# A change to a kernel

A Trainium2 kernel in Tile. Each change is traced through the code before it is run; then its result is given, and at the end why.

## The inputs

From the reference program:

~~~python
D_MODEL = 2048
BATCH = 1
SEQ = 512
DEPTH = 1
CHUNK = 64
PLE_DIM = 256
EPS = 1e-6
ATT_HEAD_DIM = 64
ATT_WIDTH = D_MODEL // 2
ATT_HEADS = ATT_WIDTH // ATT_HEAD_DIM
BAND_CHUNKS = 9
MAX_REL_DIST = 256
GLA_HEADS = 4
GLA_WIDTH = D_MODEL // 2
GLA_DV = GLA_WIDTH // GLA_HEADS
GLA_KEY_WIDTH = GLA_WIDTH // 2
GLA_DK = GLA_KEY_WIDTH // GLA_HEADS
GLA_GATE_RANK = 16
GLA_GATE_TAU = 16.0
MIX_WIDTH = ATT_WIDTH + GLA_WIDTH
IN_SPLITS = (ATT_WIDTH, ATT_WIDTH, ATT_WIDTH,
             GLA_KEY_WIDTH, GLA_KEY_WIDTH,
             GLA_WIDTH, GLA_WIDTH,
             GLA_GATE_RANK)
IN_PROJ_WIDTH = sum(IN_SPLITS)
D_FF = 5632
CONV_WIDTH = 3
kernel_name = "hybrid_chunked_attn_gla_convffn_ple"
_drawn_inputs = setup_inputs
def setup_inputs(seed: int = 0) -> dict:
    key = jax.random.key(seed)
    ks = jax.random.split(key, 20)
    f32 = jnp.float32
    def nrm(k, shape, scale):
        return jax.random.normal(k, shape, f32) * scale
    def gain(k, shape):
        return 1.0 + 0.05 * jax.random.normal(k, shape, f32)
    return {
        "x": nrm(ks[0], (BATCH, SEQ, D_MODEL), 1.0),
        "p": nrm(ks[1], (DEPTH, BATCH, SEQ, PLE_DIM), 1.0),
        "norm_mix_w": gain(ks[2], (DEPTH, D_MODEL)),
        "w_in": nrm(ks[3], (DEPTH, D_MODEL, IN_PROJ_WIDTH), D_MODEL ** -0.5),
        "att_rel_bias": nrm(ks[4], (DEPTH, ATT_HEADS, 2 * MAX_REL_DIST + 1), 0.3),
        "w_gla_gate_up": nrm(ks[5], (DEPTH, GLA_GATE_RANK, GLA_KEY_WIDTH), GLA_GATE_RANK ** -0.5),
        "b_gla_gate": nrm(ks[6], (DEPTH, GLA_KEY_WIDTH), 0.5),
        "gla_norm_w": gain(ks[7], (DEPTH, GLA_DV)),
        "w_out": nrm(ks[8], (DEPTH, MIX_WIDTH, D_MODEL), MIX_WIDTH ** -0.5),
        "norm_ffn_w": gain(ks[9], (DEPTH, D_MODEL)),
        "w_ffn_up": nrm(ks[10], (DEPTH, D_MODEL, 2 * D_FF), D_MODEL ** -0.5),
        "w_ffn_conv": nrm(ks[11], (DEPTH, CONV_WIDTH, 2 * D_FF), CONV_WIDTH ** -0.5),
        "b_ffn_conv": nrm(ks[12], (DEPTH, 2 * D_FF), 0.02),
        "w_ffn_down": nrm(ks[13], (DEPTH, D_FF, D_MODEL), D_FF ** -0.5),
        "norm_ple_w": gain(ks[14], (DEPTH, D_MODEL)),
        "w_ple_gate": nrm(ks[15], (DEPTH, D_MODEL, D_MODEL), D_MODEL ** -0.5),
        "w_ple_proj": nrm(ks[16], (DEPTH, PLE_DIM, D_MODEL), PLE_DIM ** -0.5),
        "final_norm_w": gain(ks[17], (D_MODEL,)),
    }
def setup_inputs(seed=0):
    import zlib
    import numpy as np
    out = dict(_drawn_inputs(seed))
    spreads = {}
    factors = {'gla_norm_w': 2.707, 'b_ffn_conv': 4.21, 'norm_ple_w': 21.289, 'att_rel_bias': 3.219}
    for name, (base, spread) in spreads.items():
        noise = np.random.default_rng([zlib.crc32(name.encode()), seed]).standard_normal(out[name].shape)
        drawn = base * np.exp(spread * noise) if base else spread * noise
        out[name] = __import__('jax').numpy.asarray(drawn.astype(out[name].dtype))
    for name, factor in factors.items():
        out[name] = (out[name] * factor).astype(out[name].dtype)
    return out
~~~

## The kernel

This version passes the check below. Parts that the changes do not touch are left out, as marked.

~~~python
from contextlib import ExitStack
import concourse.bass as bass
import concourse.tile as tile
from concourse import mybir
from concourse.masks import make_identity
from concourse._compat import with_exitstack
F32 = mybir.dt.float32
F32R = mybir.dt.float32r
I32 = mybir.dt.int32
AF = mybir.ActivationFunctionType
ALU = mybir.AluOpType
P = 128
T = 512
D = 2048
KD = D // P
# ... lines 16 to 37 left out
def encoder_block(ctx: ExitStack, tc: tile.TileContext, A, out):
    nc = tc.nc
    PSUM = bass.MemoryType.PSUM
    cp = ctx.enter_context(tc.tile_pool(name="const", bufs=1))
    tp = ctx.enter_context(tc.tile_pool(name="tmp", bufs=1))
    pg = ctx.enter_context(tc.tile_pool(name="pages", bufs=1))
# ... lines 44 to 59 left out
    vec, act, ten = InOrder(nc.vector), InOrder(nc.scalar), InOrder(nc.tensor)
    syn, pool = InOrder(nc.sync), InOrder(nc.gpsimd)
    def in_order(on, loads=False):
        for e in (vec, act, ten):
            e.on = on
        syn.on = pool.on = loads
    ident = cp.tile([P, P], F32, name="ident")
    make_identity(nc, ident)
# ... lines 68 to 76 left out
    rb = cp.tile([P, T], F32, name="rb")
# ... lines 78 to 105 left out
    def wtile(src, name, parts=1, between=None):
# ... lines 107 to 110 left out
        for i in range(parts):
# ... lines 112 to 115 left out
            act.activation(hi[:, c], raw[:, c], AF.Copy)
            vec.tensor_tensor(lo[:, c], raw[:, c], hi[:, c].bitcast(F32), ALU.subtract)
# ... lines 118 to 125 left out
    def proj(po, srcs, acts, name, order=None):
# ... lines 127 to 129 left out
        tiles = {}
        for i, kt in enumerate(order):
            h = kt // per
# ... lines 133 to 135 left out
            o = (kt % per) * P
            mm3(po, hi[:, o:o + P], lo[:, o:o + P], acts[kt], i == 0, i == nk - 1)
    def split(dst, src):
        nc.scalar.activation(dst[:, 0, :], src, AF.Copy)
        nc.vector.tensor_tensor(dst[:, 1, :], src, dst[:, 0, :].bitcast(F32), ALU.subtract)
    def split_scaled(dst, src, col):
        nc.scalar.activation(dst[:, 0, :], src, AF.Copy, scale=col)
        nc.vector.scalar_tensor_tensor(dst[:, 1, :], src, col, dst[:, 0, :].bitcast(F32), ALU.mult, ALU.subtract)
    def sq_acc(src, first, cl=slice(0, T)):
        if first:
            act.activation(acc[:, cl], src, AF.Square)
        else:
            s = tp.tile([P, T], F32, tag="sq", name="sq")[:, cl]
            act.activation(s, src, AF.Square)
            vec.tensor_tensor(acc[:, cl], acc[:, cl], s, ALU.add)
    def rstd_tok(parts, n, dst):
        nt = parts[0].shape[1] // P
        ms = psum_aux("ms")
        for t in range(nt):
            for i, sumsq in enumerate(parts):
                ten.matmul(ms[:, t:t + 1], sumsq[:, t * P:(t + 1) * P], ones[:, 0:1],
                                 start=i == 0, stop=i == len(parts) - 1)
        w = tp.tile([P, 4 * TT], F32, tag="tok", name="tok", bufs=2)
        a, y, t = w[:, 0:nt], w[:, TT:TT + nt], w[:, 2 * TT:2 * TT + nt]
        vec.tensor_scalar(a, ms[:, 0:nt], 1.0 / n, EPS, ALU.mult, ALU.add)
        act.activation(y, a, AF.Sqrt)
        vec.reciprocal(y, y)
        vec.tensor_tensor(t, y, y, ALU.mult)
        vec.scalar_tensor_tensor(t, t, -0.5, a, ALU.mult, ALU.mult)
        vec.scalar_tensor_tensor(dst, t, 1.5, y, ALU.add, ALU.mult)
    def rstd_bc(rt):
        nt = rt.shape[1]
        dg = tp.tile([P, T], F32, tag="dg", name="dg")
        for t in range(nt):
            vec.tensor_scalar(dg[:, t * P:(t + 1) * P], ident, rt[:, t:t + 1], None, ALU.mult)
        pb = psum_aux("pb")[:, :nt * P]
        ten.matmul(pb, ones, dg[:, :nt * P], start=True, stop=True)
        return pb
    def rstd_wide(ones_r, parts, n, dst, a):
        c = parts[0].shape[1]
        ms = psum_aux("msw")[:, :c]
        for i, q in enumerate(parts):
            ten.matmul(ms, ones_r, q, start=i == 0, stop=i == len(parts) - 1)
        act.activation(dst, ms, AF.Ln, scale=1.0 / n, bias=epst)
        t = tp.tile([P, T], F32, tag="dg", name="nwt")[:, :c]
        vec.tensor_scalar(a, ms, 1.0 / n, EPS, ALU.mult, ALU.add)
        act.activation(dst, dst, AF.Exp, scale=-0.5)
        vec.tensor_tensor(t, dst, dst, ALU.mult)
        vec.scalar_tensor_tensor(t, t, -0.5, a, ALU.mult, ALU.mult)
        vec.scalar_tensor_tensor(dst, t, 1.5, dst, ALU.add, ALU.mult)
    w_all = hp.tile([P, 6 * 1024 + 136], F32R, name="w")
    h_all = hp.tile([P, 8 * 2048], F32R, name="h1")
    def h_view(kt):
        return h_all[:, 1024 * kt:1024 * kt + 1024].rearrange("p (h t) -> p h t", h=2)
    pairs = [pg.tile([P, 2, T], F32, tag=t, name=f"pair_{t}") for t in PAIR_TAGS]
    def xslot(i, name):
        return pairs[i % 8][:, i // 8, :]
    cols = cp.tile([P, 4 * KD + 6], F32, name="cols")
    nmix, nffn, nple, nfin = (cols[:, i * KD:(i + 1) * KD] for i in range(4))
    bgate = cols[:, 4 * KD:4 * KD + 4]
    gnw = cols[:, 4 * KD + 4:4 * KD + 6]
    h1 = []
    first = xslot(0, "x0_0")
    nc.scalar.dma_start(first, A["x"][0])
    nc.scalar.dma_start(cols, A["cols"])
    nc.scalar.activation(warm, ones[:, 0:1], AF.Copy)
    def load_input(kt):
        xt = xslot(kt, f"x0_{kt}") if kt else first
        if kt:
            nc.sync.dma_start(xt, A["x"][kt])
        h = h_view(kt)
        split_scaled(h, xt, nmix[:, kt:kt + 1])
        h1.append(h)
        return xt
    def first_values(src):
        ps = [psum_mm(f"v0_{t}") for t in range(TT)]
        for kp in range(KD // 2):
            if kp == 4:
                gate_weights()
            xs = []
            if kp > 0:
                xs.append(load_input(2 * kp))
            hi, lo = wtile(src[0, kp], f"wv0_{kp}", 2 if kp < 2 else 1,
                           (lambda: xs.append(load_input(0))) if kp == 0 else None)
            xs.append(load_input(2 * kp + 1))
# ... lines 221 to 226 stand in the diff
    def values_page(ps, hi, lo, kp):
        for j in range(2):
            kt = 2 * kp + j
            wh = hi[:, j * T:(j + 1) * T]
            wl = lo[:, j * T:(j + 1) * T]
            for t in range(TT):
                sl = slice(t * P, (t + 1) * P)
                ten.matmul(ps[t], h1[kt][:, 0, sl], wh, start=kt == 0, stop=False)
                ten.matmul(ps[t], h1[kt][:, 0, sl], wl, start=False, stop=False)
                ten.matmul(ps[t], h1[kt][:, 1, sl], wh, start=False, stop=kt == KD - 1)
    def values_out(ps, c, tiles, ts=range(TT)):
        for t in ts:
            act.activation(tiles[t], ps[t], AF.Copy, scale=rtok[:, t:t + 1])
            pool.dma_start(vgd[2 * c:2 * c + 2, :, t].rearrange("h p v -> p h v"),
                                tiles[t].rearrange("p (h v) -> p h v", h=2))
    def first_stats():
        rstd_tok([acc], D, rtok)
        nc.scalar.activation(rb, rstd_bc(rtok), AF.Copy)
    xa = []
    def scratch(name, shape):
        return dp.tile(list(shape), F32, name=name)
    def operand_scratch(name, kb):
        n = (min(4, kb), kb - 4)
        return {(op, g): dp.tile([P, n[g] * 256], F32, name=f"{name}_{op}{g}") for op in OPS for g in range(2)}
    def store_operand(xd, op, k, src):
        c = k % 4 * 256
        nc.sync.dma_start(xd[op, k // 4][:, c:c + 256], src)
    def store_pair(xd, k, a, b, t=None):
        t = (page("x", "tp") if t is None else t).rearrange("p (o t) -> p o t", o=4)
        a0, a1, b0, b1 = a[:, 0:256], a[:, 256:512], b[:, 0:256], b[:, 256:512]
        ops = dict(R11=a0, R21=b0, R22=b1, N1=t[:, 0, :], T3=t[:, 1, :], N2=t[:, 2, :], T4=t[:, 3, :])
        def store(*names):
            for op in names if xd else ():
                store_operand(xd, op, k, ops[op])
        store("R11", "R21", "R22")
        vec.tensor_tensor(ops["N1"], a0, a1, ALU.subtract)
        store("N1")
        vec.tensor_tensor(ops["T3"], b1, a1, ALU.subtract)
        store("T3")
        vec.scalar_tensor_tensor(ops["N2"], ops["N1"], -1.0, b1, ALU.mult, ALU.subtract)
        store("N2")
        vec.scalar_tensor_tensor(ops["T4"], ops["N2"], -1.0, b0, ALU.mult, ALU.subtract)
        store("T4")
        return ops
    H_TAGS = [(op, g) for g in range(2) for op in ("N1", "T3", "T4", "R22")]
    def xtile(op, g, name, dt=F32R):
        if (op, g) not in H_TAGS:
            return xa[0].tile([P, 2, 1024], dt, tag=f"{op}{g}", name=name)
        c = 2048 * H_TAGS.index((op, g))
        return h_all[:, c:c + 2048].rearrange("p (h n) -> p h n", h=2)
    mixd = operand_scratch("mix", 8)
    ppd = scratch("ppd", (8, 2, P, T))
    nbank = [0]
    aux_tags = ["b4", "b5", "b6", "b7"]
    def aux_bank(name):
        nbank[0] += 1
        return pp_.tile([P, T], F32, tag=aux_tags[nbank[0] % len(aux_tags)], name=name)
    class Stage:
        def __init__(self, name, units, kb, xd, weights, after, sums, edge, last=PLAIN, begin=None, begin_at=0,
                     chained=False, pace=None, late=(), single=False, ends=(None, None)):
            self.name, self.kb, self.xd, self.weights, self.after = name, kb, xd, weights, after
            self.begin, self.begin_at, self.pace, self.late = begin, begin_at, pace, late
            self.chained, self.tail, self.quarter = chained, [None, None], None
            self.n = (4, kb - 4 - 2 * chained)
            self.x, self.pieces = {}, {}
            n = len(units)
            how = [ends[0] or edge] * 2 + [sums] * (n - 4) + [ends[1] or edge] * 2
            self.units = [Unit(self, u, last if i >= n - 2 else PLAIN, how[i])
                          for i, u in enumerate(units)]
            for i in range(n):
                self.units[i].pos = i
            if single:
                self.groups = [[u] for u in self.units]
                return
            self.units[0].first = True
            for i in range(2):
                self.units[i].head = i
                self.units[n - 2 + i].last = i
            self.groups = [self.units[:2]] + [[u] for u in self.units[2:-2]] + [self.units[-2:]]
        def piece(self, op, k):
# ... lines 307 to 316 left out
        def split(self, op, g, body=True, tails=(0, 1)):
# ... lines 318 to 320 left out
            if body:
                act.activation(t[:, 0, :w], raw.bitcast(F32), AF.Copy)
                vec.tensor_tensor(raw, raw.bitcast(F32), t[:, 0, :w].bitcast(F32), ALU.subtract)
            if self.chained and g == 1:
                for i in tails:
                    c, src = slice(512 + 256 * i, 768 + 256 * i), self.tail[i][op]
                    act.activation(t[:, 0, c], src, AF.Copy)
                    vec.tensor_tensor(t[:, 1, c], src, t[:, 0, c].bitcast(F32), ALU.subtract)
# ... lines 329 to 386 left out
    def sum_add(unit, name):
        q = {"S1": "L22", "S3": "L11", "S2": "S1", "S4": "S2"}[name]
        tc.keep_in_program_order(nc.gpsimd.dma_start(
            sumd[unit, name], sumd[unit, q] if q[0] == "S" else unit.stage.weights(unit.u, q), accum_op=ALU.add))
# ... lines 391 to 432 left out
    def prep_high(i, own=None):
# ... lines 434 to 453 left out
        act.activation(hi[:, :n], raw[:, :n], AF.Copy)
        unit.w[prod] = hi, lo
        return unit, key, hi[:, :n], lo[:, :n], raw[:, :n]
    def prep_low(p):
        if p:
            unit, key, hi, lo, raw = p
            vec.tensor_tensor(lo, raw, hi.bitcast(F32), ALU.subtract)
# ... lines 461 to 465 left out
    def product(unit, prod, at=None, between=None):
# ... lines 467 to 476 left out
        for p in range(3):
            for k in range(kb):
# ... lines 479 to 483 left out
                ten.matmul(t, w, x, start=fresh and p == k == 0, stop=p == 2 and k == kb - 1, **kw)
    def collect(unit, prod):
# ... lines 486 to 499 left out
        if quarter not in unit.have:
            unit.have.add(quarter)
            act.activation(dst, t, AF.Copy, scale=float(sign))
        else:
            vec.tensor_tensor(dst, dst, t, ALU.add if sign > 0 else ALU.subtract)
# ... lines 505 to 520 left out
    def squares(unit, at, c=slice(0, T)):
        def square(s):
            if unit.first and s == 0:
                act.activation(acc[:, c], unit.xs[:, s, c], AF.Square)
            else:
                sqt[unit, s] = tp.tile([P, T], F32, tag="sq", name="sq")[:, c]
# ... lines 527 to 533 left out
    def weighted(col, unit):
        m = unit.u
        for s in range(2):
            act.activation(unit.o[:, s, :], unit.xs[:, s, :], AF.Copy, scale=col[:, m + 8 * s:m + 8 * s + 1])
    def last_quarter(nxt, col):
        def quarter(unit, name):
# ... lines 540 to 542 left out
            if name == "C11":
                t = page("x", "tp").rearrange("p (o t) -> p o t", o=4)
# ... lines 545 to 548 left out
            def scale():
                act.activation(unit.o[:, s, c], unit.xs[:, s, c], AF.Copy, scale=col[:, m + 8 * s:m + 8 * s + 1])
            def parts():
                if name == "C12":
                    vec.tensor_tensor(t["N1"], a0, a1, ALU.subtract)
                    vec.scalar_tensor_tensor(t["N2"], t["N1"], -1.0, b1, ALU.mult, ALU.subtract)
                    vec.tensor_tensor(t["T3"], b1, a1, ALU.subtract)
                if name == "C21":
                    vec.scalar_tensor_tensor(t["T4"], t["N2"], -1.0, b0, ALU.mult, ALU.subtract)
            agenda[now[0] + 1] += [(1, add), (2, scale)]
# ... lines 559 to 571 left out
    rb2 = rb[:, None, :].broadcast_to([P, 2, T])
    held = {}
    def after_up(unit):
        f = unit.u
        def scale():
            vec.tensor_tensor(unit.o, unit.o, rb2, ALU.mult)
            unit.c = page("c", "cv").rearrange("p (s t) -> p s t", s=2)
        def tap(s, j):
            blk = s * FB + f
            u, c = unit.o[:, s, :], unit.c[:, s, :]
            if j == 2:
                act.activation(c, u, AF.Identity, scale=cw[:, blk, 2:3], bias=cw[:, blk, 3:4])
# ... lines 584 to 595 left out
        return [(0, 1, scale), (0, 2, lambda: [tap(0, 2), tap(1, 2)]), (1, 1, lambda: [tap(0, 1), tap(0, 0)]),
# ... lines 597 to 602 left out
    def weigh_block(u, xs, s):
        act.activation(xs[:, s, :], xs[:, s, :], AF.Copy, scale=nfin[:, u + 8 * s:u + 8 * s + 1])
# ... lines 605 to 615 left out
    order, f0, slots = [], 0, {}
# ... lines 617 to 627 left out
        u.slot = slots[u.u]
# ... lines 629 to 631 left out
    def product3(po, hi, lo, x, c, first, last):
        ten.matmul(po, hi, x[0][:, c], start=first, stop=False)
        ten.matmul(po, hi, x[1][:, c], start=False, stop=False)
        ten.matmul(po, lo, x[0][:, c], start=False, stop=last)
    def embedding(unit):
        hi, lo = unit.w["PP"]
        for i in range(4):
# ... lines 639 to 645 left out
            act.activation(o[:, i % 2, :], pp, AF.Copy)
# ... lines 647 to 652 left out
    def attend(unit):
# ... lines 654 to 665 left out
        def high():
# ... lines 667 to 669 left out
            for s in range(2):
                a = slice(s * 64, s * 64 + 64)
                act.activation(M["Q", s][a], o[a, 0, :], AF.Copy, scale=0.125)
                for r in (a, slice(64 - s * 64, 128 - s * 64)):
                    act.activation(M["Kh", s][r], o[a, 1, :], AF.Copy)
        def low():
            for s in range(2):
                a, z = slice(s * 64, s * 64 + 64), slice(64 - s * 64, 128 - s * 64)
                vec.scalar_tensor_tensor(M["Q", s][z], o[a, 0, :], 0.125, M["Q", s][a].bitcast(F32), ALU.mult, ALU.subtract)
                for r in (a, z):
                    vec.tensor_tensor(M["Kl", s][r], o[a, 1, :], M["Kh", s][a].bitcast(F32), ALU.subtract)
        def scores(h):
            for s in range(2):
                psc = M["psc", s, h] = psum_aux("psc")
                for i, qt in enumerate(TILES[h]):
# ... lines 685 to 687 left out
                    ten.matmul(psc[:, w], ql, M["Kh", s][:, :nn], start=True, stop=False)
                    ten.matmul(psc[:, w], ql, M["Kl", s][:, :nn], start=False, stop=True)
# ... lines 690 to 707 left out
        def turn(h):
            for s in range(2):
                ptr = M["ptr", s] = psum_aux("ptr")
                for i, qt in enumerate(TILES[h]):
                    for kt in range(qt + 1):
                        ten.transpose(ptr[:, (2 * i + kt) * P:(2 * i + kt + 1) * P], M["sc", s, qt][:, kt * P:(kt + 1) * P], ident)
        def evict(h):
# ... lines 715 to 718 left out
            for s in range(2):
                act.activation(pt[:, s], M["ptr", s][:, :n], AF.Copy)
        def values(h):
            if h == 0:
                M["y"] = pp_.tile([P, T], F32, tag="b3", name="py")
            for i, qt in enumerate(TILES[h]):
                for kt in range(qt + 1):
                    for s in range(2):
                        o = (2 * i + kt) * P
                        ten.matmul(M["y"][s * 64:(s + 1) * 64, qt * P:(qt + 1) * P], M["V"][:, kt, s * 64:(s + 1) * 64],
                                   M["PT", h][:, s, o:o + P], start=kt == 0, stop=kt == qt)
        def result():
            if b % 2 == 0:
                ypair[:] = [page("c", "yp").rearrange("p (s t) -> p s t", s=2)]
            act.activation(ypair[0][:, b % 2, :], M["y"], AF.Copy)
# ... lines 734 to 747 left out
            vec.tensor_tensor(unit.o, unit.o, M["on"], ALU.mult)
# ... lines 749 to 790 left out
    for unit, at in ((front.units[13], 1), (front.units[14], -2)):
# ... lines 792 to 797 left out
        for at in (3, *range(16, 7 * len(st.units) - 14, 21)):
# ... lines 799 to 829 left out
    def embedding_split(raw):
        t = xtile("N2", 0, "ps")
        ps_[:] = [t[:, 0], t[:, 1]]
        act.activation(ps_[0], raw, AF.Copy)
        vec.tensor_tensor(ps_[1], raw, ps_[0].bitcast(F32), ALU.subtract)
# ... lines 835 to 880 left out
    def times_norm(unit, s, c):
        o = unit.o[:, s, c]
        r = rb[:, None, c].broadcast_to([P, 2, 256]) if isinstance(s, slice) else rb[:, c]
# ... lines 884 to 905 left out
    for n in range(2):
        u = stages[-1].units[n - 2]
        at = end + 4 + n
        agenda[at].append((1, lambda u=u: vec.tensor_tensor(u.o[:, 0, lo_half], u.o[:, 0, lo_half], rb[:, lo_half], ALU.mult)))
# ... lines 910 to 912 left out
    def mean_square(c):
        n = (c.stop - c.start) // P
        ms = psum_aux("ms")
        for t in range(n):
            ten.matmul(ms[:, t:t + 1], acc[:, c.start + t * P:c.start + t * P + P], ones[:, 0:1], start=True, stop=True)
        return ms[:, :n]
    def rstd_begin(ms):
        n = ms.shape[1]
        w = tp.tile([P, 4 * TT], F32, tag="tok", name="tok", bufs=2)
# ... lines 922 to 933 left out
    def norm_step(i):
        if i == 11:
            norm["ms"] = mean_square(slice(0, T))
        elif i == 12:
            norm["dg"] = tp.tile([P, T], F32, tag="dg", name="dg")
            r = rstd_end(norm["w"])
            for t in range(TT):
                vec.tensor_scalar(norm["dg"][:, t * P:(t + 1) * P], ident, r[:, t:t + 1], None, ALU.mult)
        elif i == 13:
            norm["pb"] = psum_aux("pb")
            ten.matmul(norm["pb"], ones, norm["dg"], start=True, stop=True)
        elif i == 14:
            act.activation(rb, norm["pb"], AF.Copy)
# ... lines 947 to 958 left out
        syn.dma_start(raw, value_page("L21" if prod == "P7" else PRODUCTS[prod][0], j))
    def sum_load(v, j):
        raw = v["sum"][j] = pg.tile([P, 1024], F32, tag=SUM_TAGS[j], name=f"wva_s{j}")
        syn.dma_start(raw, value_page("L21", j))
    def sum_more(v, n, name):
        prod, j = v["pages"][n]
        raw = v["raw"][n] if prod == "P7" else v["sum"][j]
        v["raw"][n] = raw
        pool.dma_start(raw, value_page(name, j), accum_op=ALU.add)
    def sum_right(v, j):
        vec.tensor_tensor(v["sum"][j], v["sum"][j], v["l22"].pop(j), ALU.add)
        v["raw"][12 + j] = v["sum"][j]
    def value_split(v, n):
        if n < len(v["pages"]):
            raw = v["raw"].pop(n)
            if v["pages"][n][0] == "P4":
                v["l22"][v["pages"][n][1]] = raw
            hi, lo = v["tiles"][n] = weight_pages(72 if n < 26 else 24)
            act.activation(hi, raw, AF.Copy)
            vec.tensor_tensor(lo, raw, hi.bitcast(F32), ALU.subtract)
    def values_product(v, prod):
        op = PRODUCTS[prod][1]
        acc2 = v["ps"][VALUE_BANKS[prod]]
        fresh = prod in ("P1", "P2", "P4", "P5")
        for j in range(4):
            n = 4 * VALUE_ORDER.index(prod) + j
            if n + 4 < 12:
                value_load(v, n + 4)
            value_split(v, n + 2)
            for f in plan.get(n, ()):
                f()
            hi, lo = v["tiles"].pop(n)
            for i in range(2):
                k = 2 * j + i
                x = front.piece(op, k)
                wh, wl = hi[:, i * T:(i + 1) * T], lo[:, i * T:(i + 1) * T]
                for t in range(2):
                    sl = slice(t * P, t * P + P)
                    kw = {} if fresh else {"skip_group_check": True}
                    first, last = fresh and k == 0, k == 7
                    ten.matmul(acc2[t], x[:, 0, sl], wh, start=first, stop=False, **kw)
                    ten.matmul(acc2[t], x[:, 0, sl], wl, start=False, stop=False, **kw)
                    ten.matmul(acc2[t], x[:, 1, sl], wh, start=False, stop=last, **kw)
    def values_collect(v, prod):
        acc2 = v["ps"][VALUE_BANKS[prod]]
        parts = {"P1": (("C11", 1, 0),), "P2": (("C11", 1, 1),), "P4": (("C21", -1, 0),), "P5": (("C22", -1, 0),),
                 "P6": (("C12", 1, 0),), "P3": (("C12", 1, 1),), "P7": (("C21", -1, 1), ("C22", -1, 1))}[prod]
        for quarter, sign, done in parts:
            c, h = int(quarter[1]) - 1, int(quarter[2]) - 1
            for i in range(2):
                dst = xslot(VALUE_SLOTS[quarter] + 8 * i, "va")
                if quarter not in v["have"]:
                    act.activation(dst, acc2[i], AF.Copy, scale=float(sign))
                else:
                    vec.tensor_tensor(dst, dst, acc2[i], ALU.add if sign > 0 else ALU.subtract)
                if done:
                    store = lambda on, c=c, h=h, i=i, dst=dst: on.dma_start(
                        vad[4 * c:4 * c + 4, :, 2 * h + i].rearrange("b p v -> p b v"), dst.rearrange("p (b v) -> p b v", b=4))
                    if prod == "P7":
                        agenda[2 + i].append((0, lambda store=store: store(nc.sync)))
                    else:
                        store(pool)
            v["have"].add(quarter)
    shim = ctx.enter_context(tc.tile_pool(name="shim", bufs=1, side="right")).tile([P, 112], F32, tag="shim", name="shim")
    nc.gpsimd.memset(shim, 0.0)
    xa.append(ctx.enter_context(tc.tile_pool(name="xa", bufs=1, side="right")))
    gctx = ExitStack()
    gp = gctx.enter_context(tc.tile_pool(name="gla", bufs=1, side="right"))
    def gt(tag, cols=T, dt=F32):
        return gp.tile([P, cols], dt, tag=tag, name="g_" + tag)
    causal = gp.tile([P, P], I32, name="causal")
    nc.gpsimd.memset(causal, 1)
    nc.gpsimd.affine_select(causal, causal, pattern=[[1, P]], compare_op=ALU.is_ge, fill=0, base=0, channel_multiplier=-1)
    ones_r = gp.tile([P, P], F32R, name="ones_r")
    dec = [gp.tile([P, 4 * NCH + TT], F32, name=f"dec{h}") for h in range(4)]
    G = {}
    def gate_weights():
        nc.scalar.activation(ones_r, ones, AF.Copy)
        upr, gl = gt("t9"), gt("t10", 256)
        nc.gpsimd.memset(upr[96:P], 0.0)
# ... lines 1039 to 1052 stand in the diff
            held_tiles[key] = make()
        t, w = held_tiles[key], src.shape[1]
        act.activation(t[:, 0, c:c + w], src, AF.Copy)
        vec.tensor_tensor(t[:, 1, c:c + w], src, t[:, 0, c:c + w].bitcast(F32), ALU.subtract)
        for i, name in enumerate(names):
            front.pieces[name, k] = t[:, :, c + 256 * i:c + 256 * i + 256]
    def scale_pair(k):
        for i in (k, k + 8):
            x = xslot(i, "")
            vec.scalar_tensor_tensor(x, x, nmix[:, i:i + 1], rb, ALU.mult, ALU.mult)
        halves(("R11", k // 4), lambda: xtile("R11", k // 4, "in_R11"), k % 4 * 256, xslot(k, "")[:, 0:256], ("R11",), k)
    def right(k):
        op, g = ("R21", "N2")[k // 4], k // 2 % 2
        halves((op, g), lambda: xtile(op, g, "in_R2"), k % 2 * 512, xslot(k + 8, ""), ("R21", "R22"), k)
    def differences(k):
        a, b = xslot(k, ""), xslot(k + 8, "")
        a0, a1, b0, b1 = a[:, 0:256], a[:, 256:512], b[:, 0:256], b[:, 256:512]
        vec.tensor_tensor(a0, a0, a1, ALU.subtract)
        vec.tensor_tensor(a1, b1, a1, ALU.subtract)
        vec.scalar_tensor_tensor(b1, a0, -1.0, b1, ALU.mult, ALU.subtract)
        vec.scalar_tensor_tensor(b0, b1, -1.0, b0, ALU.mult, ALU.subtract)
    def spread_differences(k):
        op, g = H_TAGS[k]
        halves(k, lambda: xtile(op, g, "in_d"), 0, pairs[k].rearrange("p s t -> p (s t)"), ("N1", "T3", "T4", "N2"), k)
# ... lines 1077 to 1094 stand in the diff
    def gate_up():
        for h in range(4):
            pz = G["pz", h] = psum_aux("pz")
            ten.matmul(pz, G["up2"][:, h * P:(h + 1) * P], G["lr"], start=True, stop=True)
    def gate_abs(hs):
        for h in hs:
            e = G["e", h] = gt(f"t{2 * h}")
            act.activation(e, G["pz", h], AF.Abs, bias=bgate[:, h:h + 1])
    def gate_min(hs):
        for h in hs:
            m = G["m", h] = gt(f"t{2 * h + 1}")
            vec.tensor_scalar(m, G["pz", h], bgate[:, h:h + 1], 0.0, ALU.add, ALU.min)
    def gate_exp(hs):
        for h in hs:
            act.activation(G["e", h], G["e", h], AF.Exp, scale=-1.0)
    def gate_ln(hs):
        for h in hs:
            act.activation(G["e", h], G["e", h], AF.Ln, bias=1.0)
    def gate_sum(hs):
        for h in hs:
            vec.tensor_tensor(G["m", h], G["m", h], G["e", h], ALU.subtract)
    def gate_scan(hs):
        for h in hs:
            vec.tensor_tensor_scan(G["e", h], G["reset"], G["m", h], 0.0, ALU.mult, ALU.add)
    def gate_decay(hs):
        for h in hs:
            e = G["e", h]
            last = e.rearrange("p (c j) -> p c j", j=CHUNK)[:, :, CHUNK - 1:CHUNK]
            act.activation(dec[h][:, 0:NCH].rearrange("p (c j) -> p c j", j=1), last, AF.Exp, scale=1.0 / TAU)
            act.activation(G["m", h], e, AF.Exp, scale=1.0 / TAU)
            act.activation(e, e, AF.Exp, scale=-1.0 / TAU)
    def gate_small(hs):
        for h in hs:
            d = dec[h]
            part = lambda i, n=NCH: d[:, i * NCH:i * NCH + n].rearrange("p (t c) -> p t c", c=2 if n == NCH else 1)
            de, to_end, pair = part(0), part(1), part(4, TT)
            vec.tensor_tensor(pair, de[:, :, 0:1], de[:, :, 1:2], ALU.mult)
            vec.tensor_copy(to_end[:, :, 0:1], pair)
            vec.tensor_copy(to_end[:, :, 1:2], de[:, :, 1:2])
    def second_values(src):
        raw, tiles = {}, {}
        first = {"ps": None}
        def load(k):
            if k < KD // 2:
                raw[k] = page("wr", f"wv1_{k}_r")
                syn.dma_start(raw[k], src[1, k])
            else:
                if k == KD // 2:
                    use_rings({"wr": ("r1", "r2", "r0", "r3")})
                value_load(va, k - KD // 2)
        def split_page(k):
            if k < KD // 2:
                hi, lo = tiles[k] = weight_pages()
                act.activation(hi, raw[k], AF.Copy)
                vec.tensor_tensor(lo, raw.pop(k), hi.bitcast(F32), ALU.subtract)
            else:
                value_split(va, k - KD // 2)
        todo = {0: [(gate_low,), (scale_pair, 2), (right, 0)],
                1: [(scale_pair, 3), (differences, 0), (right, 1)],
                2: [(gate_up,), (gate_abs, (0, 1)), (scale_pair, 4), (gate_min, (0, 1))],
                3: [(gate_abs, (2, 3)), (scale_pair, 5), (gate_min, (2, 3)), (right, 2)],
                4: [(gate_exp, (0, 1, 2, 3)), (scale_pair, 6), (differences, 1), (right, 3)],
                5: [(gate_ln, (0, 1, 2, 3)), (scale_pair, 7), (differences, 2)],
                6: [(spread_differences, 0), (differences, 3), (spread_differences, 1)],
                7: [(spread_differences, 2), (spread_differences, 3), (right, 4), (differences, 4)]}
        for k in range(3):
            load(k)
        in_order(True)
# ... lines 1163 to 1169 stand in the diff
        for k in range(KD // 2):
            load(k + 4)
            split_page(k + 2)
            for f, *a in todo[k]:
                f(*a)
            values_page(ps, *tiles.pop(k), k)
        va["first"] = ps
    def linear(unit):
        h = unit.u - 12
        k, q = unit.o[:, 0], unit.o[:, 1]
        en, eb, d = G["e", h], G["m", h], dec[h]
        M = {}
        chunks = lambda x: x.rearrange("p (c j) -> p c j", j=CHUNK)
        pairs_ = lambda x: x.rearrange("p (t c j) -> p t c j", c=2, j=CHUNK)
        half = lambda i, c: d[:, i * NCH:i * NCH + NCH].rearrange("p (t c j) -> p t c j", c=2, j=1)[:, :, c].broadcast_to([P, TT, CHUNK])
        token = lambda t: slice(t * P, (t + 1) * P)
        def load_v():
            M["V"] = [gt(t).rearrange("p (t v) -> p t v", t=2) for t in ("t9", "t10")]
            for i in range(2):
                tc.keep_in_program_order(nc.sync.dma_start(M["V"][i], vgd[h][:, 2 * i:2 * i + 2]))
        def keys():
            vec.tensor_tensor(en, k, en, ALU.mult)
            M["kd"] = gt("t8")
            vec.tensor_tensor(chunks(M["kd"]), chunks(en), d[:, NCH:2 * NCH].rearrange("p (t c) -> p t c", c=1)
                              .broadcast_to([P, NCH, CHUNK]), ALU.mult)
        def queries():
            vec.tensor_tensor(pairs_(k)[:, :, 0], pairs_(en)[:, :, 0], half(0, 0), ALU.mult)
            vec.scalar_tensor_tensor(eb, q, float(P) ** -0.5, eb, ALU.mult, ALU.mult)
        def turn():
            pkt = M["pkt"] = psum_aux("pkt")
            for t in range(TT):
                ten.transpose(pkt[:, token(t)], M["kd"][:, token(t)], ident)
            pat = M["pat"] = psum_aux("pat")
            for t in range(TT):
                ten.matmul(pat[:, token(t)], en[:, token(t)], eb[:, token(t)], start=True, stop=True)
            for t in range(TT):
                e0, o0 = t * P, t * P + CHUNK
                ten.matmul(pat[0:CHUNK, o0:o0 + CHUNK], k[:, e0:e0 + CHUNK], eb[:, o0:o0 + CHUNK], start=True, stop=True)
        def mask():
            vec.copy_predicated(G["attn"].rearrange("p (t j) -> p t j", j=P), causal[:, None, :].broadcast_to([P, TT, P]),
                                M["pat"].rearrange("p (t j) -> p t j", j=P))
        def turned():
            act.activation(G["kT"], M["pkt"], AF.Copy)
        def from_start():
            vec.tensor_tensor(pairs_(eb)[:, :, 1], pairs_(eb)[:, :, 1], half(0, 0), ALU.mult)
        def updates():
            two = [psum_aux("pu") for _ in range(2)]
            M["pu"] = [two[0][:, 0:256], two[0][:, 256:512], two[1][:, 0:256]]
            for t in range(TT - 1):
                ten.matmul(M["pu"][t], G["kT"][:, token(t)], M["V"][t // 2][:, t % 2], start=True, stop=True)
        def states():
            S = gt("S", 768)
            M["S"] = [None] + [S[:, 256 * t:256 * t + 256] for t in range(3)]
            vec.tensor_copy(M["S"][1], M["pu"][0])
            for t in range(1, TT - 1):
                vec.scalar_tensor_tensor(M["S"][t + 1], M["S"][t], d[:, 4 * NCH + t:4 * NCH + t + 1], M["pu"][t], ALU.mult, ALU.add)
        def outputs():
            M["po"] = [psum_aux("po") for _ in range(2)]
            for v in range(2):
                for t in range(TT):
                    c = slice(v * P, v * P + P)
                    ten.matmul(M["po"][v][:, token(t)], M["V"][t // 2][:, t % 2, c], G["attn"][:, token(t)], start=True, stop=t == 0)
                    if t > 0:
                        ten.matmul(M["po"][v][:, token(t)], M["S"][t][:, c], eb[:, token(t)], start=False, stop=True)
        def out_squares():
            M["s2"] = gt("t8")
            if h % 2 == 0:
                o = page("c", "o").rearrange("p (s t) -> p s t", s=2)
                M["o"] = [o[:, v] for v in range(2)]
            else:
                M["o"] = [gt(f"t{2 * (h // 2) + v}") for v in range(2)]
            M["sq"] = tp.tile([P, T], F32, tag="sq", name="osq")
            act.activation(M["s2"], M["po"][0], AF.Square)
            act.activation(M["sq"], M["po"][1], AF.Square)
            for v in range(2):
                act.activation(M["o"][v], M["po"][v], AF.Copy)
        def square_sum():
            vec.tensor_tensor(M["s2"], M["s2"], M["sq"], ALU.add)
        def square_high():
            act.activation(G["s"][:, 0], M["s2"], AF.Copy)
        def square_low():
            s = G["s"]
            vec.tensor_tensor(s[:, 1], M["s2"], s[:, 0].bitcast(F32), ALU.subtract)
        def mean():
            M["ms"] = psum_aux("msw")
            for i in range(2):
                ten.matmul(M["ms"], ones_r, G["s"][:, i], start=i == 0, stop=i == 1)
# ... lines 1257 to 1259 left out
        def root():
            rg = M["rg"] = tp.tile([P, T], F32, tag="sq", name="rg")
            act.activation(rg, M["ms"], AF.Ln, scale=1.0 / 256, bias=epst)
            act.activation(rg, rg, AF.Exp, scale=-0.5)
        def root_end():
            t, rg = tp.tile([P, T], F32, tag="dg", name="nwt"), M["rg"]
# ... lines 1266 to 1277 left out
    def linear_pages():
        t = pg.tile([P, 2, T], F32, tag="r7", name="attn_kT")
        G["attn"], G["kT"] = t[:, 0], t[:, 1]
        nc.gpsimd.memset(G["attn"], 0.0)
        G["s"] = pg.tile([P, 2, T], F32R, tag="r6", name="squares")
# ... lines 1283 to 1289 left out
    def second_out(ts):
        if not out_tiles:
            out_tiles.extend((gt("t8"), gt("t9"), gt("S", 768)[:, :T], tp.tile([P, T], F32, tag="sq", name="v_out")))
# ... lines 1293 to 1381 left out
    def sums_by_token(parts, ms=None, done=True):
# ... lines 1383 to 1385 left out
        for n, q in enumerate(parts):
            for t in range(2):
                ten.matmul(ms[:, t:t + 1], q[:, t * P:t * P + P], ones[:, 0:1], start=first and n == t == 0,
                           stop=done and n == len(parts) - 1, skip_group_check=True)
        return ms
    def root_begin(ms):
        w = tp.tile([P, 4 * TT], F32, tag="tok", name="tok", bufs=2)
        a, y, t, r = (w[:, 2 * q:2 * q + 2] for q in range(4))
        act.activation(y, ms, AF.Sqrt, scale=1.0 / D, bias=epst)
        vec.tensor_scalar(a, ms, 1.0 / D, EPS, ALU.mult, ALU.add)
        return a, y, t, r
    def root_end(c, a, y, t, r):
# ... lines 1398 to 1401 left out
        dg = tp.tile([P, T], F32, tag="dg", name="dg")[:, c]
        for i in range(2):
            vec.tensor_scalar(dg[:, i * P:(i + 1) * P], ident, r[:, i:i + 1], None, ALU.mult)
        return dg
    def spread(dg):
        pb = bank("pb")[1][:, 0:256]
        ten.matmul(pb, ones, dg, start=True, stop=True)
        return pb
    def finish(c, r, ms, queue=None):
        for m in ms:
            t = x3[m][:, :, c]
            vec.tensor_tensor(t, t, r[:, None, :].broadcast_to([P, 2, 256]), ALU.mult)
# ... lines 1414 to 1416 left out
    def weigh_part(unit, ss, c):
        for s in ss:
            m = unit.u + 8 * s
            act.activation(unit.xs[:, s, c], unit.xs[:, s, c], AF.Copy, scale=nfin[:, m:m + 1])
    def turn(n):
        t = bank("turned")[1]
        for b in range(4):
            m, s = 2 * (n % 2) + b // 2, b % 2
            c = slice(256 + n // 2 * P, 384 + n // 2 * P)
            ten.transpose(t[:, b * P:b * P + P], x3[m][:, s, c], ident)
        return t
    def turned_out(n, t, r):
# ... lines 1429 to 1431 left out
        act.activation(o, t, AF.Copy, scale=r[:, n // 2:n // 2 + 1])
# ... lines 1433 to 1435 left out
    def turn_first(m):
        t = psum_aux("turned")
        for b in range(4):
            ten.transpose(t[:, b * P:b * P + P], x3[m][:, b % 2, b // 2 * P:b // 2 * P + P], ident)
        return t
    def turned_first_out(m, t, r):
        o = spare("turned")[:, :T]
        for i in range(2):
            c = slice(256 * i, 256 * i + 256)
            act.activation(o[:, c], t[:, c], AF.Copy, scale=r[:, i:i + 1])
# ... lines 1446 to 1503 left out
def _vblocks(w):
    import numpy as np
    return np.ascontiguousarray(w.reshape(KD // 2, 2, P, 2, T).transpose(3, 0, 2, 1, 4).reshape(2, KD // 2, P, 1024))
def _layout(x, p, norm_mix_w, w_in, att_rel_bias, w_gla_gate_up, b_gla_gate, gla_norm_w,
# ... lines 1508 to 1513 left out
    a = {
        "x": c(x[0].T).reshape(KD, P, T),
# ... lines 1516 to 1522 left out
        "w_gate": c(wi[:, 6144:6160].reshape(KD, P, 16).transpose(1, 0, 2).reshape(P, KD * 16)),
# ... lines 1524 to 1530 left out
    for ci, n in enumerate(CHUNKS):
        wd = w_ffn_down[0][f0 * P:(f0 + n) * P]
        a[f"w_dn{ci}"] = c(wd.reshape(2, n // 2, P, KD, P).transpose(3, 0, 2, 1, 4).reshape(KD, 2, P, n // 2 * P))
# ... lines 1534 to 1537 left out
def kernel(**inputs):
# ... lines 1539 to 1546 left out
    out = nc.dram_tensor("out_0", (KD, P, T), F32, kind="ExternalOutput").ap()
# ... lines 1548 to 1564 left out
~~~

## The check

Each version is built for the chip and then run in the instruction-level simulator with its race detector on. The run must end, and the outputs must be finite and agree with the reference within bounds. A version can fail by a data race, a semaphore race, a deadlock, NaN or inf, wrong values, a read of memory that it has not written, or a refusal by the build. The simulator fills memory that was never written with NaN and refuses most reads of bytes that still belong to an earlier tile. Tile gives a tile its slot at its first write; tiles of one tag take their slots in the order in which the code first writes them, while other ready work may be reordered; a deadlock over slots is found when the kernel is built.

## Change 1, to the kernel above

~~~diff
--- before.py
+++ after.py
@@ -221,6 +221,7 @@
             sq_acc(xs[0], kp == 0)
             sq_acc(xs[1], False)
             if kp == KD // 2 - 1:
+                gate_rank()
                 first_stats()
             values_page(ps, hi, lo, kp)
         values_out(ps, 0, [gt(f"t{t}") for t in range(TT)])
@@ -1039,14 +1040,12 @@
         for i in range(3):
             nc.sync.dma_start(upr[32 * i:32 * i + 32], A["gate_up"])
         nc.sync.dma_start(gl, A["w_gate"])
-        up2, glh = G["up2"], G["glh"] = gt("t8", T, F32R), gt("S", 608, F32R)
+        up2 = G["up2"] = gt("t8", T, F32R)
         nc.scalar.activation(up2, upr, AF.Copy)
         nc.vector.tensor_tensor(up2[64:96], upr[64:96], up2[64:96].bitcast(F32), ALU.subtract)
-        nc.scalar.activation(glh[:, KD * 32:], ident[:, 0:96], AF.Copy, scale=0.0)
         gl3 = gl.rearrange("p (k r) -> p k r", r=16)
-        g3 = glh[:, :KD * 32].rearrange("p (k r) -> p k r", r=32)
-        nc.scalar.activation(g3[:, :, 0:16], gl3, AF.Copy)
-        nc.vector.tensor_tensor(g3[:, :, 16:32], gl3, g3[:, :, 0:16].bitcast(F32), ALU.subtract)
+        nc.vector.tensor_tensor(gl3, gl3, nmix[:, :, None].broadcast_to([P, KD, 16]), ALU.mult)
+        G["gl"] = gl
     held_tiles = {}
     def halves(key, make, c, src, names, k):
         if key not in held_tiles:
@@ -1077,18 +1076,20 @@
     def gate_rank():
         plr = psum_aux("plr")
         for kt in range(KD):
-            w = G["glh"][:, kt * 32:kt * 32 + P]
-            ten.matmul(plr, w, h1[kt][:, 0, :], start=kt == 0, stop=False)
-            ten.matmul(plr, w, h1[kt][:, 1, :], start=False, stop=kt == KD - 1)
-        G["plr"] = plr
+            g = 32 * (kt % 4)
+            ten.matmul(plr[g:g + 16], G["gl"][:, kt * 16:kt * 16 + 16], xslot(kt, ""), start=kt < 4, stop=kt >= KD - 4)
+        lf = G["lf"] = tp.tile([P, T], F32, tag="dg", name="lf")[0:16]
+        act.activation(lf, plr[0:16], AF.Copy)
+        for g in range(32, P, 32):
+            vec.tensor_tensor(lf, lf, plr[g:g + 16], ALU.add)
     def gate_low():
-        lr, lf = gt("t9", T, F32R), tp.tile([P, T], F32, tag="dg", name="lf")[0:32]
+        lr, lf = gt("t9", T, F32R), G["lf"]
         G["lr"] = lr
-        vec.tensor_tensor(lf, G["plr"][0:32, :], rb[0:32, :], ALU.mult)
-        act.activation(lr[0:32], lf, AF.Copy)
-        act.activation(lr[64:96], lf, AF.Copy)
-        act.activation(lr[96:P], rb[96:P], AF.Copy, scale=0.0)
-        vec.tensor_tensor(lr[32:64], lf, lr[0:32].bitcast(F32), ALU.subtract)
+        vec.tensor_tensor(lf, lf, rb[0:16, :], ALU.mult)
+        act.activation(lr, rb, AF.Copy, scale=0.0)
+        act.activation(lr[0:16], lf, AF.Copy)
+        act.activation(lr[64:80], lf, AF.Copy)
+        vec.tensor_tensor(lr[32:48], lf, lr[0:16].bitcast(F32), ALU.subtract)
         reset = G["reset"] = gt("t10")
         nc.gpsimd.memset(reset, 1.0)
         nc.gpsimd.memset(reset.rearrange("p (c j) -> p c j", j=CHUNK)[:, :, 0:1], 0.0)
@@ -1163,7 +1164,6 @@
         split_page(0)
         split_page(1)
         load(3)
-        gate_rank()
         scale_pair(0)
         scale_pair(1)
         ps = [psum_mm(f"v1_{t}") for t in range(TT)]
~~~

### Trace

1. The diff, hunk by hunk.
 - `first_values`: `gate_rank()` is now called at `kp == KD // 2 - 1` (kp 7), directly before `first_stats()`.
 - `gate_weights`: `glh` (tag `S`, F32R [P, 608]) and its split are gone. `gl` (tag `t10`, F32 [P, 256]) is multiplied in place by `nmix` and kept as `G["gl"]`. `up2` stays in `t8`.
 - `gate_rank`: 16 matmuls in F32 go into `plr[g:g+16]`, g = 0, 32, 64, 96. A new tile `lf` from pool `tp`, tag `dg`, gathers the four parts.
 - `gate_low`: it no longer makes `lf` but takes `G["lf"]`; `lr` (tag `t9`) is zeroed whole and then filled in 16-row bands.
 - `second_values`: the old `gate_rank()` call is removed.

2. `gate_weights`, the weight scaling. `gl3` is [P, 16, 16] with (k, r), and `nmix[:, :, None].broadcast_to([P, KD, 16])` is [P, 16, 16] as well. Both inputs are SBUF and cover all partitions from 0, so they start in the same quadrant. `gl` is filled by `nc.sync.dma_start(gl, A["w_gate"])` and `cols` by `nc.scalar.dma_start(cols, A["cols"])`, both before this read. The layout `w_gate` = `reshape(KD, P, 16).transpose(1, 0, 2)` puts block kt at columns 16·kt, the slice that `gate_rank` takes. Every byte is written under its name.

3. Matmul operands. kt = 0 gives g = 0, stationary [128, 16], moving `xslot(0, "")` = `pairs[0][:, 0, :]`, [128, 512], output 16 partitions × 512 fp32, which is one bank. kt = 7 gives g = 96, slot `pairs[7][:, 0, :]`. kt = 15 gives g = 96, slot `pairs[7][:, 1, :]`. Both operands are F32. Output starts are 0/32/64/96, which the Trainium skill (TensorE: Matmul & The Clock Gate) allows as column tile positions. Is the data of x present and unscaled? `load_input(kt)` writes each slot but slot 0, which `nc.scalar.dma_start(first, A["x"][0])` fills, with kt = 15 loaded at kp 7 before the `gate_rank()` line. The first in-place change is `scale_pair` in `second_values`, which is later in the code. The operands hold x, and x·(nmix·w) is the product wanted.

4. Accumulation flags. Does one group's start wipe another's partial sum? `start=kt < 4` fires once for each g: kt 0, 1, 2, 3. The Trainium skill (PSUM — Partial Sum Buffer) gives the cleared region as the bank × the quadrants written, and says that groups in different quadrants of one bank are independent. Group g = 32 takes kt 1, 5, 9, 13, with start at 1 and stop at 13. All four use K = 128, so there is no row-tile pair. This closes.

5. The gathering. `act.activation(lf, plr[0:16], AF.Copy)` writes rows 0–15; then for g = 32, 64, 96 `vec.tensor_tensor(lf, lf, plr[g:g + 16], ALU.add)` has one SBUF and one PSUM input, so at most one PSUM tensor and no pair of SBUF inputs in different quadrants. Rows 16–31 of each quadrant are never read. No unwritten byte is touched.

6. Slot of `lf`. The line is `tp.tile([P, T], F32, tag="dg", name="lf")[0:16]`. The pool is `tc.tile_pool(name="tmp", bufs=1)` and the call has no `bufs=`, so tag `dg` has one slot. Which tile takes it next? Code order at kp 7:
 - `gate_rank()`: first write of `lf`, tag `dg`.
 - `first_stats()`: `rstd_tok([acc], D, rtok)` uses tag `tok`, then `rstd_bc(rtok)` has `dg = tp.tile([P, T], F32, tag="dg", name="dg")`, first written by `vec.tensor_scalar(dg[:, t * P:(t + 1) * P], ident, rt[:, t:t + 1], None, ALU.mult)`.
 
 The second tile can have the slot only when every access of `lf` has been made. Is the last access before that point? No: `gate_low` holds `vec.tensor_tensor(lf, lf, rb[0:16, :], ALU.mult)`, then the two copies into `lr` and the subtraction into `lr[32:48]`. `gate_low` stands in `todo[0]` of `second_values`; since it takes `G["lf"]` it follows `gate_rank`, and `first_stats()` comes in the very next line after `gate_rank()`.

7. Does the last access of `lf` need the second `dg` tile? `rb` is written by `nc.scalar.activation(rb, rstd_bc(rtok), AF.Copy)`. That source is `pb`, which `ten.matmul(pb, ones, dg[:, :nt * P], ...)` writes from `dg`. The multiply in `gate_low` reads this `rb`. The chain is therefore:
 - first write of `dg` waits for the release of `lf`;
 - release of `lf` waits for the multiply by `rb`;
 - `rb` waits for `pb`, and `pb` for the `dg` writes.
 
 This is a closed cycle with one slot.

8. Can reordering break it? Tiles of one tag are first written in code order, so `dg` cannot go ahead of `lf`. If it did go ahead the cycle would vanish, but the first write of `lf` is the earlier one in the code. The `InOrder` switches do not enter, since every edge of the cycle is a data or slot edge. Before the change `lf` was created inside `gate_low`, after `rb` had been made and the `dg` tile of `rstd_bc` had been read by its matmul, so that order had no cycle. The cycle stands on every schedule.

9. `lr`. `act.activation(lr, rb, AF.Copy, scale=0.0)` covers all 128 rows; bands 0–15 and 64–79 get the high part, 32–47 the low part with `lf` and `lr[0:16]` both starting at partition 0. `up2` keeps high rows below 64 and low rows at 64–95, so high·high, low·high and high·low are summed, and rows 16–31 and their like are multiplied by zero. `upr` is written in rows 0–95 by the three loads and in 96–127 by the memset. The values would be sound.

10. Tags `t10` and `S`. `gl` now lives until the last matmul of `gate_rank`, and the next `t10` tile is `reset` in `gate_low`. Those matmuls need only x and `gl`, so the slot is freed without needing `reset`. Tag `S` loses its 608-column tile while `gt("S", 768)` still sets its size. No space is gained or lost there.

11. PSUM ring. `plr` takes one of b4–b7 if `psum_aux` follows `aux_bank`; its body is in lines left out. The readers of `plr` are now all in `gate_rank`, and they wait for nothing in `first_stats`, so that bank is released early. No second cycle is seen.

12. Weighing. Arithmetic, flags, partitions and initialised bytes all hold. The single fault is the one-slot tag `dg`: `lf` is held until after `rb`, and `rb` is made through the next tile of the same tag. It does not depend on timing and is met while the slots are allocated at build, before any value is computed. The forecast is a deadlock over slots.

Verdict before the run: it deadlocks (chance of passing: 3 in 100).

### Result

The version deadlocked.

~~~text
DeadlockException: Deadlock detected!
Tile wv1_3_r_628 (needed by I-629, InstDMACopy from kernel.py::55) is waiting for a slot of tag 'r2' of pool 'pages' (bufs=1); all of that tag's slots are held by wv1_0_r_618.
Tile wv1_4_r_643 (needed by I-644, InstDMACopy from kernel.py::55) is waiting for a slot of tag 'r0' of pool 'pages' (bufs=1); all of that tag's slots are held by wv1_1_r_620.
Tile wva_P13_r_935 (needed by I-936, InstDMACopy from kernel.py::55) is waiting for a slot of tag 'r3' of pool 'pages' (bufs=1); all of that tag's slots are held by pair_r3_103.
Tile wv1_5_r_687 (needed by I-688, InstDMACopy from kernel.py::55) is waiting for a slot of tag 'r1' of pool 'pages' (bufs=1); all of that tag's slots are held by wv1_2_r_622.
Tile dg_574 (needed by I-575, InstTensorScalarPtr from kernel.py::55) is waiting for a slot of tag 'dg' (without tag= or offset=, a tile's tag is its name) of pool 'tmp' (bufs=1); all of that tag's slots are held by lf_557.
If the tiles on a line above must be live at the same time, raise bufs= for their tag or give some of them another tag.
  line 1548, in kernel: with tile.TileContext(nc) as tc:
~~~

## Trying a fix

Steps 6 to 8 found this cycle: `dg_574` waits for the one slot of tag `dg`, which `lf_557` holds. The waiting `wv1` and `wva` pages are likely stalled behind it. `lf` needs another slot; tag `S`, vacated by `glh`, is idle until `states`.

~~~diff
--- before.py
+++ after.py
@@ -1079,5 +1079,5 @@
             g = 32 * (kt % 4)
             ten.matmul(plr[g:g + 16], G["gl"][:, kt * 16:kt * 16 + 16], xslot(kt, ""), start=kt < 4, stop=kt >= KD - 4)
-        lf = G["lf"] = tp.tile([P, T], F32, tag="dg", name="lf")[0:16]
+        lf = G["lf"] = gt("S")[0:16]
         act.activation(lf, plr[0:16], AF.Copy)
         for g in range(32, P, 32):
~~~

With `lf` in `S`, the `dg` tile of `rstd_bc` no longer waits for `gate_low`, so `rb` can be made. The 512 columns fit the slot that `gt("S", 768)` already sizes, and `lf` is last read in `gate_low`, before the printed users `states` and `second_out`. The remaining risk is a second fault in the new matmul groups or values, which the build stop kept from running; the trace's arithmetic makes that unlikely. Chance of passing: 88 in 100.

The patched version passed the check.

The pass confirms that `lf` in the one-slot tag `dg` was the fault and bears out the rest of change 1 for the check; the patched version was not run on a chip. The patch cures the fault and keeps all of the change. "Idle until `states`" is a guess: `second_out` takes `S` too, and left-out lines decide which comes first. A tag of its own in `tmp` is untried here and would come at the cost of space.

## Why change 1 failed

Rule, from the stated check and the build's message: tiles of one tag are first written in code order, and with one slot the next tile waits until the accesses of the one before it have ended. No later tile of that tag may therefore be needed for a value that an access of the holder waits for.

Before the change `lf` was made in `gate_low`, after `rb` existed and the `dg` tile of `rstd_bc` had been read by its matmul.

On a chip. The build stops while the instructions are being ordered, so no program exists and nothing reaches a chip.

The trace in hindsight. The forecast was right, and steps 6 to 8 decided it. Step 11 rests on the left-out body of `psum_aux` and says so with "if". The patched version keeps the lines of steps 2 to 5 and 9, and its pass leaves their flags, partition bands and zero filling standing. It also supports step 10 on tag `t10`. The trace did not predict the four waits on `r0` to `r3`; it named no second fault, and none showed once `lf` had left tag `dg`.

To carry over. When a change moves a temporary's first write earlier and leaves its last read in place, list every tile of the same tag first written in between. With one slot, check whether a value that any remaining access of the temporary needs is computed through one of them.
